# A change to a kernel

A Trainium2 kernel in Tile. Each change is traced through the code before it is run; then its result is given, and at the end why.

## The inputs

From the reference program:

~~~python
D_MODEL = 1024
BATCH = 1
SEQ = 1024
DEPTH = 1
N_HEADS = 8
N_KV_HEADS = 2
HEAD_DIM = 64
Q_WIDTH = N_HEADS * HEAD_DIM
KV_WIDTH = N_KV_HEADS * HEAD_DIM
ROPE_THETA = 500000.0
ROT_FRACTION = 4
IDX_HEADS = 8
IDX_DIM = 64
IDXQ_WIDTH = IDX_HEADS * IDX_DIM
TOPK_MAX = 256
Q_BLOCK = 128
CONV_DIM = 512
CONV_WIDTH = 3
N_BRANCHES = 2
IN_SPLIT_SIZES = (Q_WIDTH, KV_WIDTH, KV_WIDTH, IDXQ_WIDTH, IDX_DIM, IDX_HEADS,
                  CONV_DIM, CONV_DIM, CONV_DIM, N_BRANCHES * D_MODEL)
IN_WIDTH = Q_WIDTH + 2 * KV_WIDTH + IDXQ_WIDTH + IDX_DIM + IDX_HEADS + 3 * CONV_DIM + N_BRANCHES * D_MODEL
N_GROUPS = 4
EXPERTS_PER_GROUP = 8
N_EXPERTS = N_GROUPS * EXPERTS_PER_GROUP
EXPERT_TOPK = 2
D_EXPERT = 512
EXPERT_BLOCK = 128
LN_EPS = 1e-5
DEEPNORM_ALPHA = (2 * DEPTH) ** 0.25
DEEPNORM_BETA = (8 * DEPTH) ** -0.25
kernel_name = "hybrid_dsa_shortconv_hmoe_block"
_drawn_inputs = setup_inputs
def setup_inputs(seed: int = 0) -> dict:
    key = jax.random.key(seed)
    ks = jax.random.split(key, 20)
    nrm = jax.random.normal
    L = DEPTH
    v_lo = Q_WIDTH + KV_WIDTH
    v_hi = v_lo + KV_WIDTH
    w_in = nrm(ks[1], (L, D_MODEL, IN_WIDTH), jnp.float32) * D_MODEL ** -0.5
    w_in = w_in.at[:, :, v_lo:v_hi].multiply(DEEPNORM_BETA)
    return {
        "x": nrm(ks[0], (BATCH, SEQ, D_MODEL), jnp.float32),
        "w_in": w_in,
        "gate_bias": 0.01 * nrm(ks[2], (L, N_BRANCHES * D_MODEL), jnp.float32),
        "w_attn_up": nrm(ks[3], (L, Q_WIDTH, D_MODEL), jnp.float32) * Q_WIDTH ** -0.5 * DEEPNORM_BETA,
        "w_conv_up": nrm(ks[4], (L, CONV_DIM, D_MODEL), jnp.float32) * CONV_DIM ** -0.5 * DEEPNORM_BETA,
        "conv_w": nrm(ks[5], (L, CONV_WIDTH, CONV_DIM), jnp.float32) * CONV_WIDTH ** -0.5,
        "w_out": nrm(ks[6], (L, D_MODEL, D_MODEL), jnp.float32) * D_MODEL ** -0.5 * DEEPNORM_BETA,
        "ln1_g": 1.0 + 0.02 * nrm(ks[7], (L, D_MODEL), jnp.float32),
        "ln1_b": 0.02 * nrm(ks[8], (L, D_MODEL), jnp.float32),
        "router_group_w": nrm(ks[9], (L, D_MODEL, N_GROUPS), jnp.float32) * D_MODEL ** -0.5,
        "router_group_b": 0.01 * nrm(ks[10], (L, N_GROUPS), jnp.float32),
        "router_expert_w": nrm(ks[11], (L, N_GROUPS, D_MODEL, EXPERTS_PER_GROUP), jnp.float32) * D_MODEL ** -0.5,
        "router_expert_b": 0.01 * nrm(ks[12], (L, N_GROUPS, EXPERTS_PER_GROUP), jnp.float32),
        "w_gate_e": nrm(ks[13], (L, N_EXPERTS, D_MODEL, D_EXPERT), jnp.float32) * D_MODEL ** -0.5,
        "w_up_e": nrm(ks[14], (L, N_EXPERTS, D_MODEL, D_EXPERT), jnp.float32) * D_MODEL ** -0.5,
        "w_down_e": nrm(ks[15], (L, N_EXPERTS, D_EXPERT, D_MODEL), jnp.float32) * D_EXPERT ** -0.5 * DEEPNORM_BETA,
        "ln2_g": 1.0 + 0.02 * nrm(ks[16], (L, D_MODEL), jnp.float32),
        "ln2_b": 0.02 * nrm(ks[17], (L, D_MODEL), jnp.float32),
    }
def setup_inputs(seed=0):
    import zlib
    import numpy as np
    out = dict(_drawn_inputs(seed))
    spreads = {}
    factors = {'gate_bias': 41.528,
     'w_attn_up': 3.267,
     'router_group_b': 8.0,
     'router_expert_b': 21.19,
     'ln2_g': 8.152,
     'ln2_b': 8.206}
    for name, (base, spread) in spreads.items():
        noise = np.random.default_rng([zlib.crc32(name.encode()), seed]).standard_normal(out[name].shape)
        drawn = base * np.exp(spread * noise) if base else spread * noise
        out[name] = __import__('jax').numpy.asarray(drawn.astype(out[name].dtype))
    for name, factor in factors.items():
        out[name] = (out[name] * factor).astype(out[name].dtype)
    return out
~~~

## The kernel

This version passes the check below. Parts that the changes do not touch are left out, as marked.

~~~python
import math
from contextlib import ExitStack, contextmanager
import numpy as np
import concourse.bass as bass
import concourse.tile as tile
from concourse import mybir
F32 = mybir.dt.float32
F32R = mybir.dt.float32r
I16 = mybir.dt.int16
U16 = mybir.dt.uint16
I32 = mybir.dt.int32
AF = mybir.ActivationFunctionType
OP = mybir.AluOpType
AX = mybir.AxisListType
P = 128
S = 1024
D = 1024
KT = D // P
NB = S // P
NH = 8
HD = 64
NE = 32
DE = 512
TOPK = 256
LN_EPS = 1e-5
ALPHA = 2.0 ** 0.25
NEG = -1.0e30
NOVF = 15
QUOTA = {"w": 5, "c": 8, "a": 3, "g": 3}
LATE = 20000
AHEAD = 2
BATCH = 6
SPARE = (5, 6, 11)
SPAGES = 8
PREFETCH = 6
FINE = 10
ORDER = (2, 3, 6, 7, 0, 1, 4, 5)
EARLY_OUT = 5
OUT_STEP = 2
SIG = 2
ATH = 1
ROWS_AT = (0, 4)
HOLD = 50
NSQ = 2
OHB = 8
SQT = "g"
E1 = 1
MEMS = 1
G0 = 2
LO0 = 2
ATAG = "c"
OUT_AT = 3
NT = 3
LAST = 4
DVE_NORM = ()
POOL_NORM = ()
FAST = ()
FINISH = {}
LAG = 3
EARLY_FIN = False
ACT_SUB = True
YTAG = {29: "aa", 30: "ac", 31: "cw"}
MINFILL = 400.
MINFILL0 = 500.
FILLEND = 32
ET = mybir.EngineType
def build(tc, I, out):
    nc = tc.nc
    es = ExitStack()
    PSUM = bass.MemoryType.PSUM
    const = es.enter_context(tc.tile_pool(name="const", bufs=1))
    dram = es.enter_context(tc.tile_pool(name="dram", bufs=1, space=bass.MemoryType.DRAM))
    ot_d = dram.tile([P, 4, S], F32, name="ot_d")
    qn_d = dram.tile([S, 512], F32, name="qn_d")
    ga_d = dram.tile([8, P, S], F32, name="ga_d")
    gc_d = dram.tile([8, P, S], F32, name="gc_d")
    h1_d = dram.tile([S, D], F32, name="h1_d")
    y_d = dram.tile([S, D], F32, name="y_d")
    def iota(shape, pattern, base, mult, name, pool=None):
        t = (pool or const).tile(shape, F32, name=name)
        nc.gpsimd.iota(t, pattern=pattern, base=base, channel_multiplier=mult,
                       allow_small_or_imprecise_dtypes=True)
        return t
    bias01 = const.tile([P, 2 * P], F32, name="bias01")
    diff = bias01[:, P:]
    nc.gpsimd.iota(diff, pattern=[[1, P]], base=0, channel_multiplier=-1, allow_small_or_imprecise_dtypes=True)
    identr = const.tile([P, P], F32R, name="identr")
# ... lines 88 to 91 left out
    wis = const.tile([P, NB, 8], F32, name="wis")
    big = es.enter_context(tc.tile_pool(name="big", bufs=16))
    pg = es.enter_context(tc.tile_pool(name="pg", bufs=1))
    def page(name, shape=(P, 1024), dt=F32, tag="w"):
        return pg.tile(list(shape), dt, name=name, tag=tag, bufs=QUOTA[tag])
    def prio(offset):
        @contextmanager
        def g():
            tc.cur_priority += offset
            yield
            tc.cur_priority -= offset
        return g()
    def slot(name, shape=(P, 1024), dt=F32R):
        return big.tile(list(shape), dt, name=name, tag="er")
    def part(name, shape, tag, bufs, dt=F32, pool=None):
        return (pool or kv).tile(list(shape), dt, name=name, tag=tag, bufs=bufs)
    exps = {}
    def split(src, hi, lo, hi_eng="act", lo_eng="dve"):
        if hi_eng == "act":
            exps["last"] = nc.scalar.activation(hi, src, AF.Copy).ins
        else:
            nc.vector.tensor_copy(hi, src)
        eng = nc.vector if lo_eng == "dve" else nc.gpsimd
        i = eng.tensor_tensor(lo, src, hi.bitcast(F32), op=OP.subtract)
        if lo_eng == "dve":
            exps["lo"] = i.ins
    def load_split(src, r, h, l, lo_eng="dve"):
        nc.sync.dma_start(r, src)
        split(r, h, l, lo_eng=lo_eng)
    def mm3(ps, sh, sl, mh, ml, start, stop):
        nc.tensor.matmul(ps, sh, mh, start=start, stop=False)
        nc.tensor.matmul(ps, sh, ml, start=False, stop=False)
        return nc.tensor.matmul(ps, sl, mh, start=False, stop=stop).ins
    dp = ExitStack()
    ps = dp.enter_context(tc.tile_pool(name="ps", bufs=2, space=PSUM))
    def psf(name, shape=(P, 512), tag="f", dt=F32):
        return ps.tile(list(shape), dt, name=name, tag=tag, bufs={"f": 2, "l": 3, "tr": 2, "pv": 1}[tag])
    d0 = ExitStack()
    kv = d0.enter_context(tc.tile_pool(name="kv", bufs=1))
    def load_pair(name, i, cols, tag, w, rtag="w"):
        r = page("wr", [P, 2, cols], tag=rtag)
        h = page("wh", [P, 2, cols], F32R, tag)
        l = page("wl", [P, 2, cols], F32R, tag)
        load_split(I[name][:, 2 * i:2 * i + 2], r, h, l)
        w[0].extend((h[:, 0], h[:, 1]))
        w[1].extend((l[:, 0], l[:, 1]))
# ... lines 138 to 148 left out
    cosb = const.tile([P, NB, 16], F32, name="cosb")
    nc.sync.dma_start(cosb, I["rope"][0])
    sinb = const.tile([P, NB, 16], F32, name="sinb")
    nc.sync.dma_start(sinb, I["rope"][1])
    gbias = const.tile([P, 16], F32, name="gbias")
    nc.sync.dma_start(gbias, I["gate_bias"])
    cw = const.tile([P, 4, 3], F32, name="cw")
    nc.sync.dma_start(cw, I["conv_w"])
    kT = kv.tile([P, 4, S], F32R, name="kT")
    kiT = [page("kiT", dt=F32R, tag="g") for _ in range(2)]
    vhl = kv.tile([P, NB, 2, P], F32R, name="vhl")
    def load_nat(name, cols, tags):
        w = [], []
        for i in range(4):
            load_pair(name, i, cols, tags[i], w, "wg"[i % 2])
        return w
    def proj_nat(w, cols, t):
        p = psf("pj")
        for k in range(KT):
            mm3(p[:, :cols], xh[k][:, t * P:(t + 1) * P], xl[k][:, t * P:(t + 1) * P], w[0][k], w[1][k],
                k == 0, k == KT - 1)
        return p
    def rope(n, t, heads):
        c = cosb[:, t, :][:, None, :].to_broadcast([P, heads, 16])
        s0 = sinb[:, t, 0:8][:, None, :].to_broadcast([P, heads, 8])
        s1 = sinb[:, t, 8:16][:, None, :].to_broadcast([P, heads, 8])
        a = kv.tile([P, 8, 16], F32, name="ropea", tag="ropea", bufs=1)
        b = kv.tile([P, 8, 16], F32, name="ropeb", tag="ropeb", bufs=1)
        a, b = a[:, :heads], b[:, :heads]
        nc.gpsimd.tensor_tensor(b[:, :, 0:8], n[:, :, 8:16], s0, op=OP.mult)
        nc.gpsimd.tensor_tensor(b[:, :, 8:16], n[:, :, 0:8], s1, op=OP.mult)
        nc.gpsimd.tensor_tensor(a, n[:, :, 0:16], c, op=OP.mult)
        nc.gpsimd.tensor_tensor(n[:, :, 0:16], a, b, op=OP.add)
    def stack(n, flip=0):
        st = page("st", [P, NH, 2, HD], F32R, "a")
        n3 = n.rearrange("p (h d) -> p h d", h=NH)
        for a, h0, h1 in ((0, 0, NH - flip), (1, NH - flip, NH)):
            if h1 > h0:
                nc.vector.tensor_copy(st[:, h0:h1, a], n3[:, h0:h1])
                nc.gpsimd.tensor_tensor(st[:, h0:h1, 1 - a], n3[:, h0:h1], st[:, h0:h1, a].bitcast(F32),
                                        op=OP.subtract)
        return st
    def stack_T(st, qT, half):
        tr = psf("tr", (P, 4, P), "tr", F32R)
        for h in range(4):
            nc.tensor.transpose(tr[:, h], st[:, 4 * half + h].rearrange("p a d -> p (a d)"), identr)
        nc.scalar.activation(qT[:, 4 * half:4 * half + 4], tr, AF.Copy)
# ... lines 196 to 222 left out
    for t in range(2, NB):
# ... lines 224 to 229 left out
        for half in range(2):
            stack_T(st, qT, half)
        L = (t + 1) * P
        sc = kv.tile([P, L], F32, name=f"score{t}")
# ... lines 234 to 256 left out
    keys = kv.tile([P, 18 * P], U16, name="keys")
    def topk(blocks):
        ng = len(blocks)
        V = nc.vector
        def tmp(name, dt=F32):
            return const.tile([P, ng], dt, name=f"{name}{blocks[0]}")
        cnt, acc, neg, sg, off, need = [tmp(n) for n in ("cnt", "acc", "neg", "sg", "off", "need")]
        hi, lo, msk = [tmp(n, I32) for n in ("thi", "tlo", "msk")]
        L = [(t + 1) * P for t in blocks]
        key = [keys[:, sum(L[:i]):sum(L[:i + 1])] for i in range(ng)]
        def count(op, dt, c, o):
            for i in range(ng):
                V.tensor_scalar(junk[:, :L[i]], key[i].bitcast(dt), c[:, i:i + 1], None, op0=op, op1=OP.add,
                                accum_out=o[:, i:i + 1])
        def descend(name, base, dt, above=None):
            c = tmp(name)
            V.memset(c, base + 32768.0)
            for bit in range(15, -1, -1):
                count(OP.is_ge, dt, c, cnt)
                if above is not None:
                    V.tensor_tensor(cnt, cnt, above, op=OP.add)
                step = float(1 << bit)
                V.tensor_scalar(acc, cnt, TOPK - 0.5, step, op0=OP.is_ge, op1=OP.mult)
                V.scalar_tensor_tensor(c, acc, -step / 2 if bit else -1.0, c, op0=OP.add, op1=OP.add)
            return c
# ... lines 282 to 287 left out
        above = tmp("above")
        count(OP.is_gt, I16, th, above)
        V.tensor_scalar(neg, th, 0.0, None, op0=OP.is_lt)
        V.tensor_scalar(sg, neg, -2.0, 1.0, op0=OP.mult, op1=OP.add)
        V.tensor_scalar(off, neg, 65535.0, None, op0=OP.mult)
# ... lines 293 to 299 left out
        V.tensor_scalar(msk, neg, 32767.0, None, op0=OP.mult)
        V.tensor_tensor(hi, hi, msk, op=OP.bitwise_xor)
        V.tensor_scalar(hi, hi, 16, None, op0=OP.logical_shift_left)
        V.tensor_tensor(tl, tl, sg, op=OP.mult)
        V.tensor_tensor(lo, tl, off, op=OP.add)
        V.tensor_tensor(hi, hi, lo, op=OP.bitwise_or)
        for i, t in enumerate(blocks):
            s = score[t]
            T = hi.bitcast(F32)[:, i:i + 1]
# ... lines 309 to 316 left out
    def load_col(j, rtag="a"):
        r = page("cr", [P, KT, P], tag=rtag)
        h = page("ch", [P, KT, P], F32R)
        l = page("cl", [P, KT, P], F32R)
        load_split(I["w_ct"][j], r, h, l, "pool")
        return h, l
    def proj_col(j, use):
        h, l = load_col(j)
        for n in range(2):
            c = slice(n * 512, n * 512 + 512)
            p = psf("pc")
            for k in range(KT):
                mm3(p, h[:, k], l[:, k], xh[k][:, c], xl[k][:, c], k == 0, k == KT - 1)
            use(p, c)
    def load_up(name, j, late=False):
        w = page("uw", [P, 2, 4, P], F32R)
        r = page("ur", [P, 4, P], tag="a") if late else part("ur", [P, 4, P], "u", 2)
        load_split(I[name][j], r, w[:, 0], w[:, 1], "pool")
        return w
    convh, convl = [], []
    conv_y = {}
    def conv_in(i):
        cc = page("cc", tag="g")
        proj_col(3 * i, lambda p, c: nc.scalar.activation(cc[:, c], p, AF.Copy))
        proj_col(3 * i + 1, lambda p, c: nc.vector.tensor_tensor(cc[:, c], p, cc[:, c], op=OP.mult))
        y = page("y", tag="g")
        nc.vector.tensor_scalar(y, cc, cw[:, i, 2:3], None, op0=OP.mult)
        nc.vector.scalar_tensor_tensor(y[:, 1:], cc[:, :S - 1], cw[:, i, 1:2], y[:, 1:], op0=OP.mult, op1=OP.add)
        nc.vector.scalar_tensor_tensor(y[:, 2:], cc[:, :S - 2], cw[:, i, 0:1], y[:, 2:], op0=OP.mult, op1=OP.add)
        conv_y[i] = y
    def conv_out(i):
        y = conv_y[i]
        h = page("convh", dt=F32R, tag="c")
        l = page("convl", dt=F32R, tag="c")
        def gated(p, c):
            nc.vector.tensor_tensor(y[:, c], p, y[:, c], op=OP.mult)
            split(y[:, c], h[:, c], l[:, c], lo_eng="pool")
        proj_col(3 * i + 2, gated)
        convh.append(h)
        convl.append(l)
    def up_half(uw, xh, xl, n, p):
        for k in range(4):
            yield mm3(p, uw[:, 0, k], uw[:, 1, k], xh(k), xl(k), k == 0, k == 3)
    def gconv_tile(j):
        uw = load_up("w_cu", j)
        g = page("g", tag="g")
        proj_col(12 + j, lambda p, c: nc.scalar.activation(g[:, c], p, AF.Sigmoid, bias=gbias[:, 8 + j:9 + j],
                                                           scale=1.0))
        for n in range(2):
            c = slice(n * 512, n * 512 + 512)
            p = psf("pu")
            for _ in up_half(uw, lambda k: convh[k][:, c], lambda k: convl[k][:, c], n, p):
                pass
            nc.vector.tensor_tensor(g[:, c], p, g[:, c], op=OP.mult)
        nc.sync.dma_start(gc_d[j], g)
# ... lines 372 to 386 left out
    def load_att(i, c, h, l, tag):
        load_split(ot_d[:, 2 * i:2 * i + 2, c], page("ar", [P, 2, 512], tag=tag)[:, :, :c.stop - c.start], h, l)
# ... lines 389 to 418 left out
    def att_query(b):
        qn = part("aqn", [P, 512], "ah", 2)
        nc.sync.dma_start(qn, qn_d[b * P:(b + 1) * P, :])
        st = stack(qn, 4)
        qTs[b] = page("qT", [P, NH, P], F32R, "a")
        for half in range(2):
            yield 512
            stack_T(st, qTs[b], half)
    probs = {}
    def att_probs(b, hp):
        L = (b + 1) * P
# ... lines 430 to 462 left out
        def products(k0, n):
            for i, w in enumerate(halves[k0]):
                if i:
                    yield 256 * n
                for kk in range(n):
                    k = k0 + kk
                    nc.tensor.matmul(o, vhl[:, k, g], w[:, kk].rearrange("p a q -> p (a q)"), start=k + i == 0,
                                     stop=k == b and i == 1)
# ... lines 471 to 497 left out
    tensor_order.enter_context(tc.manual_schedule(engines={ET.PE}))
# ... lines 499 to 503 left out
    for i in range(FILLEND):
        const_w = MINFILL if i >= 8 else MINFILL0
        if i < len(units):
            L = (units[i][0] + 1) * P
# ... lines 508 to 560 left out
    ovr = es.enter_context(tc.tile_pool(name="ovr", bufs=1, side="right"))
    sp = es.enter_context(tc.tile_pool(name="sp", bufs=SPAGES, side="right"))
    dr = ExitStack()
    rt = dr.enter_context(tc.tile_pool(name="rt", bufs=1, side="right"))
    wr = rt.tile([P, KT, 36], F32, name="wr")
    nc.sync.dma_start(wr, I["w_router"])
    rb = rt.tile([P, 36], F32, name="rb")
    nc.sync.dma_start(rb, I["b_router"].to_broadcast([P, 36]))
    lgt = rt.tile([P, NB, 36], F32, name="lgt")
    ones = rt.tile([P, P], F32, name="ones")
    nc.vector.memset(ones, 1.0)
    woh, wol = {}, {}
    def spage(name, dt=F32):
        return sp.tile([P, 1024], dt, name=name, tag="p")
    def load_out(i):
        if i in (2, 3, 6, 7):
            h, l = spage("woh", F32R), spage("wol", F32R)
        else:
            h = page("woh", dt=F32R, tag="w" if i in (4, 5) else "c")
            l = page("wol", dt=F32R, tag="w" if i in (4, 5) else "c")
        load_split(I["w_out"][:, i], page("wor", tag="c"), h, l)
        woh[i], wol[i] = h, l
    def norm_params(pool, i):
        g = pool("lng")
        nc.sync.dma_start(g, I["ln"][2 * i:2 * i + 1].to_broadcast([P, D]))
        b = pool("lnb")
        nc.sync.dma_start(b, I["ln"][2 * i + 1:2 * i + 2].to_broadcast([P, D]))
        return g, b
    def layer_norm(s, st, g, b, o, sq):
        nc.vector.tensor_scalar(st[:, 1:2], st[:, 0:1], -1.0 / D, None, op0=OP.mult)
        nc.scalar.activation(sq, s, AF.Square, bias=st[:, 1:2], scale=1.0, accum_out=st[:, 2:3])
        nc.vector.scalar_tensor_tensor(o, s, st[:, 1:2], g, op0=OP.add, op1=OP.mult)
        nc.vector.tensor_scalar(st[:, 3:4], st[:, 2:3], 1.0 / D, LN_EPS, op0=OP.mult, op1=OP.add)
        exps["sqrt"] = nc.scalar.activation(st[:, 4:5], st[:, 3:4], AF.Sqrt).ins
        nc.vector.reciprocal(st[:, 5:6], st[:, 4:5])
        for c in (slice(0, D // 2), slice(D // 2, D)):
            exps["h1"] = nc.vector.scalar_tensor_tensor(o[:, c], o[:, c], st[:, 5:6], b[:, c], op0=OP.mult,
                                                        op1=OP.add).ins
# ... lines 599 to 605 left out
    raw0 = [page("er", tag=t) for t in "wcc"] + [rt.tile([P, 1024], F32, name="er")]
# ... lines 607 to 612 left out
    upper = rt.tile([P, P], F32, name="upper")
    nc.gpsimd.iota(upper, pattern=[[1, P]], base=0, channel_multiplier=-1, allow_small_or_imprecise_dtypes=True)
    nc.vector.tensor_scalar(upper, upper, 0.0, None, op0=OP.is_gt)
    V = nc.vector
    gates = const.tile([P, 2, NB], F32, name="gates")
    M = [ovr.tile([P, NB, NE], F32, name=f"M{k}") for k in range(2)]
    R = [rt.tile([P, NB, 2, NE], F32, name=f"R{k}") for k in range(2)]
    msum = rt.tile([P, NB, NE], F32, name="msum")
    mpre = rt.tile([P, NB + 1, NE], F32, name="mpre")
    pos = ovr.tile([P, 2, NB], F32, name="pos")
    V.memset(mpre[:, 0], 0.0)
    early = rt.tile([P, 2 * NE], F32, name="early")
    def choose(b0, b1, inline):
        n = b1 - b0
        bs = slice(b0, b1)
        def small(name, shape):
            return rt.tile([P] + list(shape), F32, name=f"{name}{b0}")
        def first_max(vals, m, name):
            mxv = small(name + "m", [n])
            V.tensor_reduce(mxv, vals, axis=AX.X, op=OP.max)
            eq = small(name + "q", [n, m])
            V.tensor_tensor(eq, vals, mxv[:, :, None].to_broadcast([P, n, m]), op=OP.is_equal)
            V.scalar_tensor_tensor(eq, eq, -64.0, iota32[:, :m][:, None, :].to_broadcast([P, n, m]), op0=OP.mult,
                                   op1=OP.add)
            ix = small(name + "i", [n])
            V.tensor_reduce(ix, eq, axis=AX.X, op=OP.min)
            return mxv, ix
        def onehot(o, ix, m, base):
            V.scalar_tensor_tensor(o, ix[:, :, None].to_broadcast([P, n, m]), base,
                                   iota32[:, :m][:, None, :].to_broadcast([P, n, m]), op0=OP.add, op1=OP.is_equal)
            return o
# ... lines 644 to 655 left out
        def odds():
            ge = small("ge", [n, 4])
            V.tensor_tensor(ge, gl, gmax[:, :, None].to_broadcast([P, n, 4]), op=OP.subtract)
            V.tensor_tensor(v1, v1, v0, op=OP.subtract)
            nc.scalar.activation(ge, ge, AF.Exp)
            nc.scalar.activation(v1, v1, AF.Exp)
            return ge
# ... lines 663 to 671 left out
        def weights(ge):
            pgrp = small("pgrp", [n])
            V.tensor_reduce(pgrp, ge, axis=AX.X, op=OP.add)
            V.tensor_scalar(v0, v1, 1.0, None, op0=OP.add)
            V.tensor_tensor(v0, v0, pgrp, op=OP.mult)
            V.reciprocal(gates[:, 0, bs], v0)
            V.tensor_tensor(gates[:, 1, bs], gates[:, 0, bs], v1, op=OP.mult)
            for k in range(2):
                exps["R"] = nc.gpsimd.tensor_tensor(R[k][:, bs, 1], M[k][:, bs],
                                                    gates[:, k, bs][:, :, None].to_broadcast([P, n, NE]),
                                                    op=OP.mult).ins
        def places():
# ... lines 684 to 696 left out
            for t in range(b0, b1):
                for k in range(2):
                    ohs[t, k] = rt.tile([P, P], F32, name="oh", tag="oh", bufs=OHB)
                    V.tensor_scalar(ohs[t, k], iota128, pos[:, k, t:t + 1], None, op0=OP.is_equal)
            return ohs
        def collect(p, ohs):
            for i, (t, k) in enumerate(ohs):
                nc.tensor.matmul(p[:, 0:2 * NE], ohs[t, k], R[k][:, t].rearrange("p a e -> p (a e)"),
                                 start=i == 0, stop=i == len(ohs) - 1)
        return places, odds, weights, collect
    xns, h1s, mixed = {}, {}, {}
    def mix_step(t, n, k):
        cs, c = slice(t % 2 * P, t % 2 * P + P), slice(n * 512, n * 512 + 512)
        m = mt[t // 2][k // 2][:, k % 2]
        mm3(mixed[t, n], m[:, 0, cs], m[:, 1, cs], woh[k][:, c], wol[k][:, c],
            k == ORDER[0], k == ORDER[-1])
    def mix(t, between):
        xn = xns[t] = page("xn", tag="g")
        nc.sync.dma_start(xn, I["x"][t * P:(t + 1) * P, :])
        st = part("lnst", [P, 8], "lnst", 2, pool=pg)
        if t == 0:
            for n in range(2):
                for u in range(2):
                    mixed[u, n] = psf("mix", tag="f" if u and n else "l")
            for k in ORDER:
                for u in range(2):
                    for n in range(2):
                        mix_step(u, n, k)
        for n in range(2):
            c = slice(n * 512, n * 512 + 512)
            if t > 1:
                mixed[t, n] = psf("mix", tag="l")
                for k in ORDER:
                    mix_step(t, n, k)
            V.scalar_tensor_tensor(xn[:, c], xn[:, c], ALPHA, mixed.pop((t, n)), op0=OP.mult, op1=OP.add,
                                   accum_out=st[:, 6 + n:7 + n])
            if n == 0:
                between()
        V.tensor_tensor(st[:, 0:1], st[:, 6:7], st[:, 7:8], op=OP.add)
        h1 = h1s[t] = page("h1", tag="a")
        layer_norm(xn, st, g1, b1, h1, page("sq", tag=SQT))
        nc.sync.dma_start(h1_d[t * P:(t + 1) * P, :], h1)
    hTs = {}
    def turn(t):
        h1, xn = h1s.pop(t), xns.pop(t)
        hT = hTs[t] = page("h1T", [P, KT, P], tag="a")
        for half in range(2):
            tr = psf("tr", (P, 4, P), "tr")
            for k in range(4):
                kk = 4 * half + k
                nc.tensor.transpose(tr[:, k], h1[:, kk * P:(kk + 1) * P], ident)
            if half and t == NB - 1:
                exps["turned"] = V.tensor_copy(hT[:, 4:8], tr).ins
            else:
                exps["turn"] = nc.scalar.activation(hT[:, 4 * half:4 * half + 4], tr, AF.Copy).ins
        with tc.issue_after(exps["turn"]):
            nc.scalar.activation(xn, h1, AF.Copy, scale=ALPHA)
        nc.sync.dma_start(y_d[t * P:(t + 1) * P, :], xn)
    def logits(t):
        hT = hTs.pop(t)
        p = psf("pj")
        for k in range(KT):
            nc.tensor.matmul(p[:, :36], hT[:, k], wr[:, k], start=k == 0, stop=k == KT - 1)
        V.tensor_tensor(lgt[:, t], p[:, :36], rb, op=OP.add)
    gidx = const.tile([P, NE], I32, name="gidx")
    gate = const.tile([P, NE], F32, name="gate")
    for t in range(NB):
        mix(t, lambda: turn(max(0, t - 1 - (t == 2))) if t > 1 else None)
        for u in range(0 if t == 2 else t - 1, t) if t > 1 else ():
            if u == 1 and t == 2:
                turn(1)
            logits(u)
        if t == BATCH:
            places, odds, weights, collect = choose(0, BATCH, False)
    ohs = places()
    with tc.issue_after(exps["sqrt"]):
        ge = odds()
    turn(NB - 1)
    logits(NB - 1)
    with tc.issue_after(exps["turned"]):
        weights(ge)
    pe = psf("pe", tag="pv")
# ... lines 779 to 783 left out
    def mpage(name, shape=(P, 1024), dt=F32, tag="m", bufs=5):
        return mg.tile(list(shape), dt, name=name, tag=tag, bufs=bufs)
    xg = {}
    def token_rows(i):
        xg[i] = page("xg", tag="a")
        nc.gpsimd.memset(xg[i], 0.0)
    raw, parts, xT, gu, act, hT = {}, {}, {}, {}, {}, {}
    def w_load(i, e, c, load):
        raw[e, c] = [spage("er") if i in SPARE else slot("er", dt=F32) for _ in range(4)]
        for j, r in enumerate(raw[e, c]):
            load(r, c, j)
    lo_tags = []
    def lo_page(j):
        if not lo_tags:
            lo_tags.extend("wwwgwwgg")
        return page("el", dt=F32R, tag=lo_tags.pop(0))
    def split_hi(e, c, j0, j1):
        if j0 == 0:
            parts[e, c] = [], []
        for j in range(j0, j1):
            parts[e, c][0].append(page("eh", dt=F32R, tag="c"))
            nc.scalar.activation(parts[e, c][0][j], raw[e, c][j], AF.Copy)
    def split_lo(e, c, engines):
        hi, lo = parts[e, c]
        r = raw[e, c]
        for eng in engines:
            j = len(lo)
            lo.append(lo_page(j))
            eng.tensor_tensor(lo[j], r[j], hi[j].bitcast(F32), op=OP.subtract)
        if len(lo) == 4:
            raw.pop((e, c))
    def w_split(e, c, pool=True):
        r = raw.pop((e, c))
        hi, lo = parts[e, c] = [], []
        for j in range(4):
            hi.append(page("eh", dt=F32R, tag="c"))
            lo.append(lo_page(j))
            split(r[j], hi[j], lo[j], lo_eng="pool" if pool and j == 3 else "dve")
        exps["ws"], exps["wv"] = exps["last"], exps["lo"]
    def gather(e, gi):
        nc.gpsimd.indirect_dma_start(out=xg[e % 3], out_offset=None, in_=h1_d,
                                     in_offset=bass.IndirectOffsetOnAxis(ap=gi, axis=0),
                                     bounds_check=S - 1, oob_is_err=False)
    def tokens_T(e):
        xT[e] = [mpage(n, [P, KT, P], F32R, "m", 5) for n in ("exh", "exl")]
        for half in range(2):
            tr = ps2.tile([P, 4, P], F32, name="etr", tag="etr")
            for k in range(4):
                kk = 4 * half + k
                nc.tensor.transpose(tr[:, k], xg[e % 3][:, kk * P:(kk + 1) * P], ident)
            split(tr, xT[e][0][:, 4 * half:4 * half + 4], xT[e][1][:, 4 * half:4 * half + 4])
    def gate_up(e, c, half):
        if half == 0:
            gu[e, c] = ps2.tile([P, DE], F32, name=f"gu{c}", tag=f"gu{c}")
        hi, lo = parts[e, c]
        for k in range(4 * half, 4 * half + 4):
            cs = slice((k % 2) * DE, (k % 2 + 1) * DE)
            mm3(gu[e, c], xT[e][0][:, k], xT[e][1][:, k], hi[k // 2][:, cs], lo[k // 2][:, cs], k == 0, k == KT - 1)
        if half == 0:
            return
        p = gu.pop((e, c))
        if c == 0:
            act[e] = mpage("sg", [P, DE], F32, "s", 2)
            nc.scalar.activation(act[e], p, AF.Sigmoid)
        V.tensor_tensor(act[e], p, act[e], op=OP.mult)
    def hidden_T(e):
        hT[e] = mpage("hT", [P, 2, 4, P], F32R, "m", 5)
        tr = ps2.tile([P, 4, P], F32, name="etr", tag="etr")
        for k in range(4):
            nc.tensor.transpose(tr[:, k], act[e][:, k * P:(k + 1) * P], ident)
        split(tr, hT[e][:, 0], hT[e][:, 1])
    def down(e, gt, between=None):
        py = [ps2.tile([P, 512], F32, name="py", tag="py", bufs=2) for _ in range(2)]
        hi, lo = parts[e, 2]
        for k in range(4):
            if between is not None:
                between(k)
            for n in range(2):
                cs = slice(n * 512, n * 512 + 512)
                mm3(py[n], hT[e][:, 0, k], hT[e][:, 1, k], hi[k][:, cs], lo[k][:, cs], k == 0, k == 3)
        if between is not None:
            between(4)
        yo = spage("yo")
        if e == NE - 1:
            keep(e, py, gt)
        for n in range(2):
            nc.scalar.activation(yo[:, n * 512:n * 512 + 512], py[n], AF.Copy, scale=gt)
        return yo
    def scatter(yo, si):
        nc.gpsimd.indirect_dma_start(out=y_d, out_offset=bass.IndirectOffsetOnAxis(ap=si, axis=0),
                                     in_=yo, in_offset=None, bounds_check=S - 1, oob_is_err=False, compute_op=OP.add)
    late = {}
    def keep(e, yo, gt=None):
        oh = spage("loh", F32R)
        yh, yl = (page("yh", [P, 2, 512], F32R, t) for t in YTAG[e])
        V.tensor_scalar(oh, iota_s, gidxf[:, e:e + 1], None, op0=OP.is_equal)
        for n in range(2):
            c = slice(n * 512, n * 512 + 512)
            if gt is None:
                with tc.issue_after(exps["ws"]), tc.issue_after(exps["wv"]):
                    split(yo[:, c], yh[:, n], yl[:, n])
            else:
                nc.scalar.activation(yh[:, n], yo[n], AF.Copy, scale=gt)
                V.scalar_tensor_tensor(yl[:, n], yo[n], gt, yh[:, n].bitcast(F32), op0=OP.mult, op1=OP.subtract)
        late[e] = oh, yh, yl
    sums = {}
    def products(t, which):
        for n in range(2):
            for i in which:
                if i == 0:
                    sums[t, n] = ps2.tile([P, DE], F32, name=f"gu{n}", tag=f"gu{n}")
                oh, yh, yl = late[NE - NT + i][:3]
                for w in (yh, yl):
                    nc.tensor.matmul(sums[t, n], oh[:, t * P:(t + 1) * P], w[:, n], start=i == 0 and w is yh,
                                     stop=i == NT - 1 and w is yl)
    def load_expert(e):
        def load(r, c, j):
            nc.sync.dma_start(r, I["w_e"][e][:, 1024 * (4 * c + j):1024 * (4 * c + j + 1)])
        return load
    chunks = [(0, 0)]
    for e in range(NE - 1):
        chunks += [(e, 1), (e + 1, 0), (e, 2)]
    chunks[-1:] = [(NE - 1, 1), (NE - 2, 2), (NE - 1, 2)]
    def next_load(i):
        if i < len(chunks):
            w_load(i, *chunks[i], load_expert(chunks[i][0]))
    raw[chunks[0]] = raw0
    for i in range(1, PREFETCH):
        next_load(i)
    with tc.manual_schedule(engines={ET.PE, ET.DVE, ET.Activation, ET.Pool}):
        G = nc.gpsimd
        with tc.issue_after(exps["sqrt"]):
            split_hi(*chunks[0], 0, 2)
        with tc.issue_after(exps["turn"]):
            split_hi(*chunks[0], 2, 4)
        for i in range(MEMS):
            token_rows(i)
        split_lo(*chunks[0], [G] * G0)
        with tc.issue_after(exps["R"]):
            split_lo(*chunks[0], [G] * (4 - G0))
            split_hi(*chunks[1], 0, 4)
        places, odds, weights, collect = choose(BATCH, NB, True)
        ohs = places()
        pi = psf("pi", tag="l")
        collect(pi, ohs)
        split_lo(*chunks[1], [G] * E1)
        V.tensor_tensor(gidx, pi[:, 0:NE], early[:, 0:NE], op=OP.add)
        V.tensor_tensor(gate, pi[:, NE:2 * NE], early[:, NE:2 * NE], op=OP.add)
        for e in range(3):
            if e >= MEMS:
                token_rows(e)
            gather(e, gidx[:, e:e + 1])
        pc = psf("pj")
        nc.tensor.matmul(pc[:, :NE], ones, mpre[:, NB], start=True, stop=True)
        cnts = ovr.tile([P, NE], F32, name="cnts")
        V.tensor_copy(cnts, pc[:, :NE])
        dr.close()
        mg = d2.enter_context(tc.tile_pool(name="mg", bufs=1, side="right"))
        ovp = d2.enter_context(tc.tile_pool(name="ovp", bufs=1, side="right"))
        dp.close()
        ps2 = d2.enter_context(tc.tile_pool(name="ps2", bufs=2, space=PSUM))
        split_lo(*chunks[1], [V] * (4 - E1))
        tokens_T(0)
    def rows_first(k):
        if k in ROWS_AT:
            for t in range(2):
                products(t, [ROWS_AT.index(k)])
    meanwhile = {NE - 2: lambda k: hidden_T(NE - 1) if k == 2 else None, NE - 1: rows_first}
    tensor_order = ExitStack()
    tensor_order.enter_context(tc.manual_schedule(engines={ET.PE}))
    if True:
        for i, (e, c) in enumerate(chunks):
            if i == HOLD:
                g2, b2 = norm_params(lambda n: slot(n, dt=F32), 1)
                sqs = [slot("sq", dt=F32) for _ in range(NSQ)]
                for sq in sqs:
                    V.memset(sq[:, 0:1], 0.0)
            next_load(i + PREFETCH)
            if i + 2 < len(chunks):
                w_split(*chunks[i + 2], i + 2 < len(chunks) - LAST)
            if c == 2:
                yo = down(e, gate[:, e:e + 1], meanwhile.get(e))
                if e < NE - NT:
                    scatter(yo, gidx[:, e:e + 1])
                else:
                    if e < NE - 1:
                        keep(e, yo)
                    late[e] += yo,
                continue
            gate_up(e, c, 0)
            if c == 0 and e > 0:
                hidden_T(e - 1)
            if c == 1:
                if e == NE - NT - 1:
                    iota_s = spage("iota_s")
                    nc.gpsimd.iota(iota_s, pattern=[[1, S]], base=0, channel_multiplier=0,
                                   allow_small_or_imprecise_dtypes=True)
                    gidxf = const.tile([P, NE], F32, name="gidxf")
                    V.tensor_copy(gidxf, gidx)
                if e + 1 < NE:
                    tokens_T(e + 1)
                if e + 3 < NE:
                    gather(e + 3, gidx[:, e + 3:e + 4])
            gate_up(e, c, 1)
    warm = const.tile([P, 1], F32, name="warm")
    eps = const.tile([P, 1], F32, name="eps")
    V.memset(eps, LN_EPS)
    def second_norm(rows):
        ys = [slot("yr", dt=F32) for t in range(NB)]
        sts = [mg.tile([P, 8], F32, name="lnst", tag="lnst", bufs=NB) for t in range(NB)]
        for t, y in enumerate(ys):
            nc.sync.dma_start(y, y_d[t * P:(t + 1) * P, :])
        def add(t, n):
            y, c = ys[t], slice(n * 512, n * 512 + 512)
            V.scalar_tensor_tensor(y[:, c], sums[t, n], 1.0, y[:, c], op0=OP.mult, op1=OP.add,
                                   accum_out=sts[t][:, 6 + n:7 + n])
        def square(t):
            y, st, sq = ys[t], sts[t], sqs[t % NSQ]
            if rows:
                V.tensor_scalar(st[:, 1:2], st[:, 6:7], st[:, 7:8], -1.0 / D, op0=OP.add, op1=OP.mult)
            else:
                nc.scalar.activation(sq, y, AF.Copy, accum_out=st[:, 0:1])
                V.tensor_scalar(st[:, 1:2], st[:, 0:1], -1.0 / D, None, op0=OP.mult)
            nc.scalar.activation(sq, y, AF.Square, bias=st[:, 1:2], scale=1.0, accum_out=st[:, 2:3])
        def root(t):
            st = sts[t]
            nc.scalar.activation(st[:, 4:5], st[:, 2:3], AF.Sqrt, bias=eps, scale=1.0 / D)
        def scale(t):
            y, st = ys[t], sts[t]
            if t in DVE_NORM:
                V.scalar_tensor_tensor(y, y, st[:, 1:2], g2, op0=OP.add, op1=OP.mult)
            elif ACT_SUB:
                nc.scalar.activation(y, y, AF.Identity, bias=st[:, 1:2], scale=1.0)
                nc.gpsimd.tensor_tensor(y, y, g2, op=OP.mult)
            else:
                nc.gpsimd.scalar_tensor_tensor(y, y, st[:, 1:2], g2, op0=OP.add, op1=OP.mult)
        def finish(t):
            y, st = ys[t], sts[t]
            if t in POOL_NORM:
                nc.scalar.activation(y, y, AF.Copy, scale=st[:, 5:6])
                nc.gpsimd.tensor_tensor(y, y, b2, op=OP.add)
            else:
                V.scalar_tensor_tensor(y, y, st[:, 5:6], b2, op0=OP.mult, op1=OP.add)
            nc.sync.dma_start(out[t * P:(t + 1) * P, :], y)
        for t in range(NB + LAG):
            if t >= LAG:
                V.reciprocal(sts[t - LAG][:, 5:6], sts[t - LAG][:, 4:5])
            if t < NB and rows:
                products(t, range(NT - 1 if t < 2 else 0, NT))
                add(t, 0)
                add(t, 1)
            if EARLY_FIN and t >= LAG:
                finish(t - LAG)
            if t < NB:
                square(t)
                root(t)
                scale(t)
            if not EARLY_FIN and t >= LAG:
                finish(t - LAG)
    with tc.manual_schedule(engines={ET.DVE, ET.Activation, ET.Pool}):
        nc.scalar.activation(warm, act[NE - 1][:, 0:1], AF.Sqrt, scale=0.0)
        second_norm([late[e] for e in late])
    tensor_order.close()
    nbx = ovr.tile([P, NE], F32, name="nbx")
    nbi = ovr.tile([P, NE], I32, name="nbi")
    V.tensor_scalar(nbi, cnts, 127.0, None, op0=OP.add)
    V.tensor_scalar(nbi, nbi, 7, None, op0=OP.arith_shift_right)
    V.tensor_scalar(nbx, nbi, -1.0, 0.0, op0=OP.add, op1=OP.max)
    oend = const.tile([P, NE], F32, name="oend")
    V.tensor_tensor_scan(oend, nbx, nbx, 0.0, op0=OP.add, op1=OP.bypass)
    obase = ovr.tile([P, NE], F32, name="obase")
    V.tensor_tensor(obase, oend, nbx, op=OP.subtract)
    ovs = const.tile([P, 2, NB], F32, name="ovs")
    ovm = ovr.tile([P, 2, NB], F32, name="ovm")
    for k in range(2):
        tmp = ovr.tile([P, NB, NE], F32, name="tmpo", tag="tmpo")
        V.tensor_tensor(tmp, M[k], obase[:, None, :].to_broadcast([P, NB, NE]), op=OP.mult)
        V.tensor_reduce(ovs[:, k], tmp, axis=AX.X, op=OP.add)
    V.scalar_tensor_tensor(ovs, ovs, 128.0, pos, op0=OP.mult, op1=OP.add)
    V.tensor_scalar(ovm, pos, 128.0, None, op0=OP.is_ge)
    V.scalar_tensor_tensor(ovs, ovs, -127.0, ovm, op0=OP.add, op1=OP.mult)
    V.tensor_scalar(ovs, ovs, -1.0, None, op0=OP.add)
    nov = const.tile([P, 1], I32, name="nov")
    V.tensor_copy(nov, oend[:, NE - 1:NE])
    it = const.tile([P, 1], F32, name="it")
    V.memset(it, 0.0)
    dg = const.tile([P, 2, NB, 2], F32, name="dg")
# ... lines 1071 to 1075 left out
    with tc.For_i(0, n_over, 1):
        ov = ovp.tile([P, 2 * NB], F32, name="ov", tag="ov")
        sc_ = ovp.tile([P, 4], F32, name="osc", tag="osc")
        V.tensor_scalar(sc_[:, 0:1], it, -128.0, None, op0=OP.mult)
        V.tensor_scalar(ov, ovs.rearrange("p k t -> p (k t)"), sc_[:, 0:1], None, op0=OP.add)
        po = ps2.tile([P, DE], F32, name="gu0", tag="gu0")
        for i in range(2 * NB):
            oh = ovp.tile([P, P], F32, name="oh2", tag="oh2", bufs=2)
# ... lines 1084 to 1086 left out
        oi = ovp.tile([P, 16], I32, name="oi", tag="oi")
        og = ovp.tile([P, 4], F32, name="og", tag="og")
        V.tensor_scalar(oi[:, 0:1], po[:, 0:1], 2.0 * S, None, op0=OP.add)
        V.tensor_copy(og[:, 0:1], po[:, 1:2])
        em = ovp.tile([P, NE], F32, name="em", tag="em")
        V.tensor_scalar(em, oend, it, None, op0=OP.is_le, op1=OP.add, accum_out=sc_[:, 1:2])
# ... lines 1093 to 1095 left out
        def load(r, c, j):
            at = oi[:, 1 + 4 * c + j:2 + 4 * c + j]
            nc.gpsimd.indirect_dma_start(out=r, out_offset=None, in_=w_rows,
                                         in_offset=bass.IndirectOffsetOnAxis(ap=at, axis=0),
                                         bounds_check=NE * P * 12 - 1, oob_is_err=False)
        token_rows(0)
        gather(0, oi[:, 0:1])
        for c in range(3):
            w_load(c, 0, c, load)
        tokens_T(0)
        for c in range(2):
            w_split(0, c)
# ... lines 1108 to 1117 left out
        V.tensor_scalar(it, it, 1.0, None, op0=OP.add)
# ... lines 1119 to 1124 left out
    def tiled(m):
        return c(m.reshape(-1, P, m.shape[1]).transpose(1, 0, 2))
# ... lines 1127 to 1153 left out
    half = 8
# ... lines 1155 to 1160 left out
def kernel(**inputs):
    import concourse.bacc as _bacc
    from concourse.bass_utils import run_bass_kernel_spmd as _run
    arrays = pack(inputs)
    nc = _bacc.Bacc("TRN2", target_bir_lowering=False, num_devices=1)
    I = {n: nc.dram_tensor(f"in_{n}", a.shape, mybir.dt.from_np(a.dtype), kind="ExternalInput").ap()
         for n, a in arrays.items()}
    out = nc.dram_tensor("out_h", (S, D), F32, kind="ExternalOutput").ap()
    with tile.TileContext(nc, schedule_with_timeline_sim=True) as tc:
        build(tc, I, out)
    r = _run(nc, [{f"in_{n}": a for n, a in arrays.items()}], core_ids=[0])
    return r.results[0]["out_h"].reshape(1, S, D)
~~~

## The check

Each version is built for the chip and then run in the instruction-level simulator with its race detector on. The run must end, and the outputs must be finite and agree with the reference within bounds. A version can fail by a data race, a semaphore race, a deadlock, NaN or inf, wrong values, a read of memory that it has not written, or a refusal by the build. The simulator fills memory that was never written with NaN and refuses most reads of bytes that still belong to an earlier tile. Tile gives a tile its slot at its first write; tiles of one tag take their slots in the order in which the code first writes them, while other ready work may be reordered; a deadlock over slots is found when the kernel is built.

## Change 1, to the kernel above

~~~diff
--- before.py
+++ after.py
@@ -812,14 +812,16 @@
             eng.tensor_tensor(lo[j], r[j], hi[j].bitcast(F32), op=OP.subtract)
         if len(lo) == 4:
             raw.pop((e, c))
-    def w_split(e, c, pool=True):
-        r = raw.pop((e, c))
-        hi, lo = parts[e, c] = [], []
-        for j in range(4):
+    def w_split(e, c, j0=0, j1=4):
+        if j0 == 0:
+            parts[e, c] = [], []
+        hi, lo = parts[e, c]
+        for j in range(j0, j1):
             hi.append(page("eh", dt=F32R, tag="c"))
             lo.append(lo_page(j))
-            split(r[j], hi[j], lo[j], lo_eng="pool" if pool and j == 3 else "dve")
-        exps["ws"], exps["wv"] = exps["last"], exps["lo"]
+            split(raw[e, c][j], hi[j], lo[j])
+        if j1 == 4:
+            raw.pop((e, c))
     def gather(e, gi):
         nc.gpsimd.indirect_dma_start(out=xg[e % 3], out_offset=None, in_=h1_d,
                                      in_offset=bass.IndirectOffsetOnAxis(ap=gi, axis=0),
@@ -832,7 +834,7 @@
                 kk = 4 * half + k
                 nc.tensor.transpose(tr[:, k], xg[e % 3][:, kk * P:(kk + 1) * P], ident)
             split(tr, xT[e][0][:, 4 * half:4 * half + 4], xT[e][1][:, 4 * half:4 * half + 4])
-    def gate_up(e, c, half):
+    def gate_up(e, c, half, later=None):
         if half == 0:
             gu[e, c] = ps2.tile([P, DE], F32, name=f"gu{c}", tag=f"gu{c}")
         hi, lo = parts[e, c]
@@ -842,17 +844,23 @@
         if half == 0:
             return
         p = gu.pop((e, c))
-        if c == 0:
-            act[e] = mpage("sg", [P, DE], F32, "s", 2)
-            nc.scalar.activation(act[e], p, AF.Sigmoid)
-        V.tensor_tensor(act[e], p, act[e], op=OP.mult)
+        def evict():
+            if c == 0:
+                act[e] = mpage("sg", [P, DE], F32, "s", 2)
+                nc.scalar.activation(act[e], p, AF.Silu)
+            else:
+                V.tensor_tensor(act[e], p, act[e], op=OP.mult)
+        if later is None:
+            evict()
+        else:
+            later.append(evict)
     def hidden_T(e):
         hT[e] = mpage("hT", [P, 2, 4, P], F32R, "m", 5)
         tr = ps2.tile([P, 4, P], F32, name="etr", tag="etr")
         for k in range(4):
             nc.tensor.transpose(tr[:, k], act[e][:, k * P:(k + 1) * P], ident)
         split(tr, hT[e][:, 0], hT[e][:, 1])
-    def down(e, gt, between=None):
+    def down(e, gt, between=None, later=None):
         py = [ps2.tile([P, 512], F32, name="py", tag="py", bufs=2) for _ in range(2)]
         hi, lo = parts[e, 2]
         for k in range(4):
@@ -864,10 +872,15 @@
         if between is not None:
             between(4)
         yo = spage("yo")
-        if e == NE - 1:
-            keep(e, py, gt)
-        for n in range(2):
-            nc.scalar.activation(yo[:, n * 512:n * 512 + 512], py[n], AF.Copy, scale=gt)
+        def evict():
+            if e == NE - 1:
+                keep(e, py, gt)
+            for n in range(2):
+                nc.scalar.activation(yo[:, n * 512:n * 512 + 512], py[n], AF.Copy, scale=gt)
+        if later is None:
+            evict()
+        else:
+            later.append(evict)
         return yo
     def scatter(yo, si):
         nc.gpsimd.indirect_dma_start(out=y_d, out_offset=bass.IndirectOffsetOnAxis(ap=si, axis=0),
@@ -880,8 +893,7 @@
         for n in range(2):
             c = slice(n * 512, n * 512 + 512)
             if gt is None:
-                with tc.issue_after(exps["ws"]), tc.issue_after(exps["wv"]):
-                    split(yo[:, c], yh[:, n], yl[:, n])
+                split(yo[:, c], yh[:, n], yl[:, n])
             else:
                 nc.scalar.activation(yh[:, n], yo[n], AF.Copy, scale=gt)
                 V.scalar_tensor_tensor(yl[:, n], yo[n], gt, yh[:, n].bitcast(F32), op0=OP.mult, op1=OP.subtract)
@@ -949,42 +961,52 @@
             for t in range(2):
                 products(t, [ROWS_AT.index(k)])
     meanwhile = {NE - 2: lambda k: hidden_T(NE - 1) if k == 2 else None, NE - 1: rows_first}
+    pending = []
     tensor_order = ExitStack()
     tensor_order.enter_context(tc.manual_schedule(engines={ET.PE}))
-    if True:
+    with tc.manual_schedule(engines={ET.DVE, ET.Activation, ET.Pool}):
         for i, (e, c) in enumerate(chunks):
             if i == HOLD:
                 g2, b2 = norm_params(lambda n: slot(n, dt=F32), 1)
                 sqs = [slot("sq", dt=F32) for _ in range(NSQ)]
+            if i == HOLD + 1:
                 for sq in sqs:
                     V.memset(sq[:, 0:1], 0.0)
             next_load(i + PREFETCH)
-            if i + 2 < len(chunks):
-                w_split(*chunks[i + 2], i + 2 < len(chunks) - LAST)
+            ahead = chunks[i + 2] if i + 2 < len(chunks) else None
+            if c == 1 and e + 1 < NE:
+                tokens_T(e + 1)
+            due, pending = pending, []
+            for f in due:
+                f()
+            if c == 1 and e + 3 < NE:
+                gather(e + 3, gidx[:, e + 3:e + 4])
+            if ahead:
+                w_split(*ahead, 0, 1)
             if c == 2:
-                yo = down(e, gate[:, e:e + 1], meanwhile.get(e))
+                yo = down(e, gate[:, e:e + 1], meanwhile.get(e), pending if e < NE - 1 else None)
                 if e < NE - NT:
-                    scatter(yo, gidx[:, e:e + 1])
+                    pending.append(lambda e=e, yo=yo: scatter(yo, gidx[:, e:e + 1]))
+                elif e < NE - 1:
+                    pending.append(lambda e=e, yo=yo: keep(e, yo))
+                    pending.append(lambda e=e, yo=yo: late.__setitem__(e, late[e] + (yo,)))
                 else:
-                    if e < NE - 1:
-                        keep(e, yo)
                     late[e] += yo,
+            else:
+                gate_up(e, c, 0)
+                if c == 0 and e > 0:
+                    hidden_T(e - 1)
+            if ahead:
+                w_split(*ahead, 1, 4)
+            if c == 2:
                 continue
-            gate_up(e, c, 0)
-            if c == 0 and e > 0:
-                hidden_T(e - 1)
-            if c == 1:
-                if e == NE - NT - 1:
-                    iota_s = spage("iota_s")
-                    nc.gpsimd.iota(iota_s, pattern=[[1, S]], base=0, channel_multiplier=0,
-                                   allow_small_or_imprecise_dtypes=True)
-                    gidxf = const.tile([P, NE], F32, name="gidxf")
-                    V.tensor_copy(gidxf, gidx)
-                if e + 1 < NE:
-                    tokens_T(e + 1)
-                if e + 3 < NE:
-                    gather(e + 3, gidx[:, e + 3:e + 4])
-            gate_up(e, c, 1)
+            if c == 1 and e == NE - NT - 1:
+                iota_s = spage("iota_s")
+                nc.gpsimd.iota(iota_s, pattern=[[1, S]], base=0, channel_multiplier=0,
+                               allow_small_or_imprecise_dtypes=True)
+                gidxf = const.tile([P, NE], F32, name="gidxf")
+                V.tensor_copy(gidxf, gidx)
+            gate_up(e, c, 1, pending)
     warm = const.tile([P, 1], F32, name="warm")
     eps = const.tile([P, 1], F32, name="eps")
     V.memset(eps, LN_EPS)
~~~

### Trace

1. The diff, hunk by hunk.
- `w_split`: takes a range `j0, j1`, all lo parts go to DVE, `exps["ws"]` and `exps["wv"]` are dropped. Tags "c" (8 slots), "w" (5), "g" (3), "er".
- `gate_up`: the eviction becomes a closure. For c == 0, `Sigmoid` plus multiply becomes `AF.Silu`. PSUM `gu0`, `gu1`, tag "s" (2).
- `down`: the eviction is deferrable. `py` (2), `yo` (tag "p", 8).
- `keep`: the two `issue_after` edges go.
- Main loop: DVE, Activation and Pool join the manual schedule. `tokens_T(e + 1)` moves first, then the `pending` closures, `gather`, the split of j = 0, the matmuls, the split of j = 1..3, and `gate_up(e, c, 1, pending)`. The `sq` memsets move to `HOLD + 1`.

2. Chunk indices. i = 0 is (0,0). For e ≥ 0, i = 3e+1 is (e,1), 3e+2 is (e+1,0), 3e+3 is (e,2). The tail is i = 90 (29,2), 91 (30,1), 92 (31,0), 93 (31,1), 94 (30,2), 95 (31,2). `ahead` exists up to i = 93.

3. Is Silu the same value? The old code gave p·sigmoid(p), which is Silu, and the Trainium skill's "ScalarE: Activation LUTs" lists `Silu`. A PSUM read into an SBUF write is legal for ScalarE. The same page states that a compiler pass puts a table load before each activation that needs one, which covers the later `Sqrt`.

4. Does each deferred closure run before its reader is traced?
- Silu of (e,0) runs at the top of the next trip, (e−1,2) or i = 1, before the multiply of (e,1) runs.
- The multiply of (e,1) runs at the top of (e+1,0), before `hidden_T(e - 1)` in that trip reads `act[e]`.
- Tail: the multiply of (30,1) runs at 92, before `hidden_T(30)`. Silu of 31 runs at 93. The multiply of (31,1) runs at 94, before `hidden_T(NE - 1)` at k == 2.
- Eviction and `keep(29)` run at 91, those of 30 at the top of 95, before `rows_first` reads `late[29]` and `late[30]`.
- Expert 31 passes `None`, so `pending` is empty at exit.
- `iota_s` and `gidxf` are set at i = 85, ahead of `keep(29)`.

The trace-time bookkeeping holds, including `late[e] + (yo,)` after `keep`.

5. Does `gather(e + 3)` overwrite rows still needed? It writes `xg[(e+3) % 3]`, which is `xg[e % 3]`, last read by `tokens_T(e)` three trips earlier. `tokens_T(e + 1)` reads a different page, and Tile tracks the write after the read.

6. Tag "c", 8 slots, under fixed orders. Chunk n takes four hi pages. At trip i, chunks i and i+1 hold all 8 slots, so page j of chunk i+2 needs a page of chunk i released. For a gate or up chunk, `hi[k // 2]` means half 0 (k = 0..3) reads pages 0 and 1, and half 1 reads pages 2 and 3.

Trip 2, chunk (1,0), `ahead` = (1,1). The ScalarE order is: Copy j0 of chunk 4, the `hidden_T(0)` Copy, then Copies j1..j3. The PE order is: half 0 of (1,0), the transposes of `hidden_T(0)`, half 1.
- j0 needs page 0, freed by half 0. Half 0 reads `xT[1]`, split at the top of trip 1, and `gu0`, whose other slot is free.
- j1 needs page 1, also freed by half 0.
- j2 and j3 need half 1, which reads only chunk 2's parts and `xT[1]`.

No PE instruction of this trip waits on a blocked ScalarE instruction behind it.

7. Trip 1, chunk (0,1). `tokens_T(1)` is now traced before the split, so its Copies precede j0 on ScalarE, and its transposes precede half 0 on PE. This ordering keeps j0 from delaying the `etr` eviction. Tag `etr` has 2 slots for its two halves, and the earlier `tr` tiles were evicted in earlier trips.

8. Trips with c == 2. j0 waits for k = 0 of `down`, which needs `py`. The previous `py` pair is evicted at the top of the trip after its `down`, earlier in ScalarE order. At i = 94 there is no `ahead`, so the Copy of `hidden_T(31)` has no split before it. At 95 the eviction of 30 runs first, then `down(31)`.

9. Lo pages, `"wwwgwwgg"`, 8 per two chunks against 5 + 3 slots. Chunk A takes w,w,w,g and chunk B takes w,w,g,g. The pattern stays aligned because j0 and j1..j3 pop in sequence.
- A+2 page 0 (w) needs a w slot: A's page 0 frees it after half 0. Page 3 (g) needs A's page 3, freed after half 1.
- B+2 page 0 needs a w slot: B's page 0 frees it after half 0.

On DVE, j0's subtract precedes the `hidden_T` subtract, and it waits only on half 0, as in step 6.

10. Tag "m", 5 slots. At the top of (e,1), `xT[e]` holds 2 and `xT[e+1]` takes 2. `hT[e-1]` was read by `down` in the trip before, so it is released by PE work traced earlier. At (e+1,0), `hT[e]` needs one slot beside `xT[e+1]`. In the tail, `xT[31]` (2), `hT[30]` and `hT[31]` make at most 4. Tag "s" holds `act[e-1]` and `act[e]`: Silu of e+1 is traced after `hidden_T(e)`, so two slots suffice.

11. Tag "er", 16 slots, with the memsets now fixed in DVE order. At the top of trip 50, raw chunks 52..55 hold 16 slots. `g2` and `b2` take the first two freed, from chunk 52's split in trip 50. Chunk 56's loads take the other two and need two more from chunk 53, split in trip 51. The `sq` memsets are written after those, at the top of trip 51, ahead of chunk 53's subtracts on DVE.

12. Can a memset get a slot? By tag order it is first written after all four loads of chunk 56. Count before trip 51's splits: chunks 53, 54, 55 hold 12, `g2` and `b2` hold 2, chunk 56's j0 and j1 hold 2. That is 16. Chunk 56's j2 waits for a raw page of chunk 53, which is released only after its DVE subtract `tensor_tensor(lo, src, ...)`. That subtract is traced after `V.memset(sq[:, 0:1], 0.0)` in the fixed DVE order.

13. Is the count of 16 right? `SPARE = (5, 6, 11)` moves three early chunks to "p", so in flight at trip i are chunks i+2..i+6, 20 pages wanted against 16, and the loads run at the limit by i = 50. Before trip 50's splits, chunks 52..55 already fill the pool, so step 12's count stands. Earlier users of "er" can only add to the load. In the old code DVE was free to run the splits ahead of the waiting memsets.

14. Weighing. The memset waits for an "er" slot behind chunk 56's loads. Those wait for chunk 53's release, which waits for DVE instructions queued behind the memset. At trip 50 the same memsets would have been worse or equal: `g2`, `b2` and both `sq` would wait on chunk 52's subtracts behind them. The shift by one trip leaves the cycle, because chunk 56 is written first. The cycle rests on `manual_schedule` fixing trace order per engine, as its use here indicates. The other steps close. The forecast is a slot deadlock found at build.

Verdict before the run: it deadlocks (chance of passing: 14 in 100).

### Result

The version deadlocked.

~~~text
DeadlockException: Deadlock detected!
Tile er_10922 (needed by I-10926, InstDMACopy from kernel.py::913) is waiting for a slot of tag 'er' (without tag= or offset=, a tile's tag is its name) of pool 'big' (bufs=16); all of that tag's slots are held by er_10730, er_10731, er_10732, er_10733, er_10788, er_10789, er_10790, er_10791, er_10841, er_10842, er_10843, er_10844, er_10920, er_10921, lnb_10916, lng_10914.
Tile eh_11115 (needed by I-11117, InstActivation from kernel.py::111) is waiting for a slot of tag 'c' of pool 'pg' (bufs=8); all of that tag's slots are held by eh_10990, eh_11021, eh_11025, eh_11029, eh_11065, eh_11082, eh_11086, eh_11090.
If the tiles on a line above must be live at the same time, raise bufs= for their tag or give some of them another tag.
  line 1191, in kernel: with tile.TileContext(nc, schedule_with_timeline_sim=True) as tc:
~~~

## Trying a fix

Step 12 found it: `er_10922` is chunk 56's third load; chunks 53 to 55, `lng`, `lnb` and two loads fill 16. `eh_11115`, chunk 55's, follows from chunk 53's missing lo parts. The memsets need an engine that those subtracts do not use: Pool.

~~~diff
--- before.py
+++ after.py
@@ -972,5 +972,5 @@
             if i == HOLD + 1:
                 for sq in sqs:
-                    V.memset(sq[:, 0:1], 0.0)
+                    nc.gpsimd.memset(sq[:, 0:1], 0.0)
             next_load(i + PREFETCH)
             ahead = chunks[i + 2] if i + 2 < len(chunks) else None
~~~

Chunk 53's subtracts no longer queue behind the memsets. Its four released slots go to chunk 56's last two loads and both `sq`, ahead of chunk 57. Pool waits meanwhile, but its next work, `scatter` of 16 and `gather` of 20, feeds nothing those subtracts need. Afterwards 12 slots carry three chunks. The tail's `keep` pages and `AF.Silu` remain untried, which is the main risk; passing is likelier than not. Chance of passing: 77 in 100.

The patched version passed the check.

The run confirms the forecast: with the memsets on Pool the build and the check pass, though the patched version was not run on a chip. It cures the fault and keeps every hunk. What it gives up is freedom on Pool, whose later `scatter` and `gather` now stand behind a wait for "er" slots. The untried tail and `AF.Silu` passed within the whole; no run tested them alone. The printed code shows no second place to mend.

## Why change 1 failed

The rule comes from the check's terms: a tile gets its slot at its first write, and the tiles of one tag are first written in code order. An instruction that waits for a slot must therefore not stand, on an engine whose order is fixed, ahead of the instructions that free the slot or of any instruction that those wait for. For chunk 53 the latter include the Copies on ScalarE whose results the subtracts read, so an engine that the subtracts do not use is not by itself enough; Pool carries neither.

In the passing kernel the expert loop fixed only PE's order, so the subtracts in `split` could overtake the waiting memsets on DVE.

On a chip. The build stops while the instructions are being ordered, so no program exists and nothing reaches a chip.

The trace in hindsight. The forecast was right. Steps 12 and 13 decided it, and their count holds.

The two runs together bear out step 14's assumption that `manual_schedule` fixes trace order on DVE: the memsets' engine is all that differs between the failing and the patched version, and waiting memsets can block the subtracts only if DVE keeps that order. Step 13's "Earlier users" of "er" rested on left-out lines; the message shows none among the holders. Step 14's claim about trip 50 was not run.

The patched version keeps all of the change but the memsets' engine, so it bears out the conclusion of steps 3 to 10 that nothing there fails; it does not test each step on its own.

To carry over. When an engine is added to `manual_schedule`, or work is moved on an engine already in it, find each first write on that engine into a tag whose slots are full. Check that neither the instructions that release the slot it waits for nor any that those wait for are traced behind it on the same engine.
